# Multi-layer sequence model forward pass with a hand-woven gated delta-rule layer

A Trainium2 kernel in Tile, and a series of changes to it. Each change is traced through the code, then its result is given.

The kernel runs a stack of sequence layers over 512 tokens of width 1024, and splits its float32 operands into a high and a low F32R half so that `mm3` builds a product from three matmuls. In `gdn_layer`, Python generators describe the work of each head, and `Weave` replays them in modelled time: `run` resumes the chain with the smallest start time, and the resumed code emits its instructions in that order inside `manual_schedule`. Keys set by `put` and awaited by `until`, and bank counts taken and released, keep emission within the number of slots of each tag. `weights`, `halves` and `projections` stream the weight units through three raw and three split slots, most units feeding `keys`, `values`, `queries` or `gates` of one head, the first feeding `rates` and the last ones the output projection. Tile adds the semaphores from the emitted order, so a read must be emitted after the write that it depends on.

## The inputs

The reference program's inputs, by name, type and shape:

~~~text
x: float32 [1, 512, 1024]
positions: int32 [1, 512]
norm_w: float32 [4, 1024]
final_norm_w: float32 [1024]
conv_w_in: float32 [1, 1024, 4096]
conv_w_conv: float32 [1, 3, 1024]
conv_w_out: float32 [1, 1024, 1024]
fox_w_in: float32 [1, 1024, 4104]
fox_b_f: float32 [1, 8]
fox_w_out: float32 [1, 1024, 1024]
gdn_w_in: float32 [1, 1024, 4112]
gdn_w_conv: float32 [1, 4, 3072]
gdn_a_log: float32 [1, 8]
gdn_dt_bias: float32 [1, 8]
gdn_norm_w: float32 [1, 128]
gdn_w_out: float32 [1, 1024, 1024]
swa_w_in: float32 [1, 1024, 2560]
swa_sinks: float32 [1, 16]
swa_w_out: float32 [1, 1024, 1024]
mem_2: float32 [1, 256, 1024]
g_mix_2: float32 [1, 1024]
w_in_2: float32 [1, 1024, 7176]
ml_conv_w_2: float32 [1, 4, 1024]
ml_conv_b_2: float32 [1, 1024]
ml_b_i_2: float32 [1, 4]
ml_b_f_2: float32 [1, 4]
ml_g_out_2: float32 [1, 4, 128]
g_mem_2: float32 [1, 1024]
w_mem_kv_2: float32 [1, 1024, 1024]
xa_g_q_2: float32 [1, 128]
xa_g_k_2: float32 [1, 128]
w_sb_out_2: float32 [1, 512, 1024]
w_ml_out_2: float32 [1, 512, 1024]
w_xa_out_2: float32 [1, 512, 1024]
w_o_2: float32 [1, 1024, 1024]
g_ffn_2: float32 [1, 1024]
w_up_2: float32 [1, 1024, 5632]
ff_conv_w_2: float32 [1, 3, 5632]
ff_conv_b_2: float32 [1, 5632]
w_down_2: float32 [1, 2816, 1024]
~~~

## The kernel

This version passes the check below. Parts that the changes do not touch are left out, as marked.

~~~python
import math
from collections import OrderedDict
from contextlib import ExitStack, contextmanager
import numpy as np
import concourse.bass as bass
from concourse import mybir
F32 = mybir.dt.float32
F32R = mybir.dt.float32r
BF16 = mybir.dt.bfloat16
I32 = mybir.dt.int32
AF = mybir.ActivationFunctionType
ALU = mybir.AluOpType
AX = mybir.AxisListType
PSUM = bass.MemoryType.PSUM
DRAM = bass.MemoryType.DRAM
P = 128
S = 512
D = 1024
NK = 8
NT = 4
EPS = 1e-6
NEG = -1e30
NW = 3
def fm_units(w, order):
    kk, n = w.shape
    u = w.reshape(kk // P, P, n // P, P).transpose(2, 1, 0, 3)
    u = u.reshape(n // P, P, kk)
    return u[np.asarray(order)]
def tm_units(w):
    kk, n = w.shape
    u = w.reshape(kk // 256, 2, P, n // 512, 512).transpose(3, 0, 2, 1, 4)
    return u.reshape(-1, P, 1024)
def small_units(w):
    kk, n = w.shape
    return w.reshape(kk // P, P, n).transpose(1, 0, 2).reshape(P, -1)
def head_rows(v):
    v = np.asarray(v)
    return np.tile(v, P // v.shape[0]).reshape(P, 1)
def cols_of(v):
    return np.asarray(v).reshape(-1, P).T
def rep_of(v):
    v = np.asarray(v).reshape(1, -1)
    return np.broadcast_to(v, (P, v.shape[1]))
def pack(inp):
    g = {k: np.asarray(v) for k, v in inp.items()}
    out = OrderedDict()
    out["xT"] = np.ascontiguousarray(g["x"][0].T).reshape(NK, P, S)
    w = g["conv_w_in"][0]
    order = [b * 8 + j for j in range(8) for b in (0, 1, 2, 3)]
    out["w0"] = np.concatenate([fm_units(w, order), fm_units(g["conv_w_out"][0], range(8))])
    w = g["fox_w_in"][0]
    order = [b * 8 + j for j in range(8) for b in (0, 1, 3)]
    out["w1"] = np.concatenate([
        tm_units(w[:, 2048:3072]), fm_units(w[:, :4096], order), fm_units(g["fox_w_out"][0], range(8))])
    out["w1f"] = small_units(w[:, 4096:])
    w = g["gdn_w_in"][0]
    order = [b * 8 + j for j in range(8) for b in ((1, 2, 0, 3) if j < 6 else (1, 2, 0))] + [30, 31]
    out["w2"] = np.concatenate([
        fm_units(w[:, :4096], order),
        fm_units(g["gdn_w_out"][0], range(8))])
    ba = np.zeros((D, 40), np.float32)
# ... lines 62 to 65 left out
    out["w3"] = np.concatenate([
        tm_units(w[:, 1024:1536]), tm_units(w[:, :1024]), fm_units(w[:, 1536:], range(8)),
        fm_units(g["swa_w_out"][0], range(8))])
    out["pos"] = np.ascontiguousarray(g["positions"][0].reshape(NT, P).T)
    w = g["w_mem_kv_2"][0]
    out["w4m"] = tm_units(w)
# ... lines 72 to 131 left out
    cons = {
        "c": OrderedDict(
            ident=np.eye(P),
            ones=np.ones((P, P)),
            freq=np.tile(inv, (P, 1)),
# ... lines 137 to 167 left out
class Stream:
    def __init__(self, kb, look=NW - 1):
        self.kb, self.look = kb, look
        self.plan, self.ready, self.pos, self.done = [], [], 0, 0
        self.slot, self.unit = 0, None
    def add(self, src, n, base=0):
        for i in range(n):
            self.plan.append(src if n == 1 else src[base + i])
    def fetch(self):
# ... lines 177 to 180 left out
        raw = kb.wp.tile([P, 1024], F32, tag="raw", name=f"raw{i}", bufs=3)[:, :n]
        nc.sync.dma_start(raw, self.plan[i])
        hi = kb.wp.tile([P, 1024], F32R, tag="whi", name=f"whi{i}", bufs=NW)[:, :n]
        lo = kb.wp.tile([P, 1024], F32R, tag="wlo", name=f"wlo{i}", bufs=NW)[:, :n]
# ... lines 185 to 187 left out
    def load(self, i):
        assert i == self.done
        self.done += 1
        n = self.plan[i].shape[-1]
        raw = self.kb.wp.tile([P, 1024], F32, tag="raw", name=f"raw{i}", bufs=3)[:, :n]
        self.kb.nc.sync.dma_start(raw, self.plan[i])
        self.ready.append((raw, None))
    def upper(self, i):
        kb, (raw, _) = self.kb, self.ready[i]
        hi = kb.wp.tile([P, 1024], F32R, tag="whi", name=f"whi{i}", bufs=NW)[:, :raw.shape[1]]
        kb.nc.scalar.copy(hi, raw)
        self.ready[i] = raw, hi
    def lower(self, i):
        kb, (raw, hi) = self.kb, self.ready[i]
        lo = kb.wp.tile([P, 1024], F32R, tag="wlo", name=f"wlo{i}", bufs=NW)[:, :raw.shape[1]]
        kb.nc.vector.tensor_sub(lo, raw, hi.bitcast(F32))
        self.ready[i] = hi, lo
    def take(self):
        r = self.ready[self.pos]
        self.ready[self.pos] = None
        self.pos += 1
        return r
    def tile(self):
        if self.slot % 8 == 0:
            self.unit = self.next()
        c = slice(self.slot % 8 * P, (self.slot % 8 + 1) * P)
        self.slot += 1
        return self.unit[0][:, c], self.unit[1][:, c]
    def next(self):
        while self.done < min(self.pos + 1 + self.look, len(self.plan)):
            self.fetch()
        r = self.ready[self.pos]
        self.ready[self.pos] = None
        self.pos += 1
        return r
TPEN, FPEN = 0.4, 0.1
class Weave:
    LATENCY = {"PE": 0.25, "ACT": 0.15, "DVE": 0.12, "POOL": 0.2}
    def __init__(self, **banks):
        self.now = 0.0
        self.free_at = dict.fromkeys(self.LATENCY, 0.0)
        self.banks = {k: [0.0] * n for k, n in banks.items()}
        self.at, self.val = {}, {}
        self.chains = []
        self.busy = dict.fromkeys(self.LATENCY, 0.0)
        self.table = None
        self.loads = 0
    def begin(self, chain, rank=1, filler=False):
        c = [self.now, chain, None, rank, filler]
        self.chains.append(c)
        self.resume(c)
    def resume(self, c):
        self.now = c[0]
        c[2] = next(c[1], None)
        if c[2] is None:
            self.chains.remove(c)
    def put(self, key, val=True):
        self.at[key], self.val[key] = self.now, val
    def release(self, bank):
        self.banks[bank].append(self.now)
    def start(self, c):
        what = c[2]
        if what[0] == "until":
            return max([c[0]] + [self.at.get(k, math.inf) for k in what[1:]])
        if what[0] == "sleep":
            return c[0]
        if what[0] == "take":
            return max(c[0], min(self.banks[what[1]], default=math.inf))
        t = max(c[0], self.free_at[what[0]])
        if len(what) > 2 and what[2]:
            t = max(t, min(self.banks[what[2]], default=math.inf))
        if len(what) > 3 and what[3] != self.table:
            t += TPEN
        return t + FPEN if c[4] else t
    def run(self):
        while self.chains:
            c = min(self.chains, key=lambda c: (self.start(c) if c[2][0] in ("until", "sleep", "take") else max(self.start(c), self.free_at[c[2][0]]), c[3]))
            t = self.start(c)
            assert t < math.inf, [(c[2], c[0]) for c in self.chains]
            what = c[2]
            if what[0] == "until":
                c[0] = t
            elif what[0] == "sleep":
                c[0] = t + what[1]
            elif what[0] == "take":
                self.banks[what[1]].remove(min(self.banks[what[1]]))
                c[0] = t
            else:
                t -= FPEN if c[4] else 0.0
                if len(what) > 2 and what[2]:
                    self.banks[what[2]].remove(min(self.banks[what[2]]))
                if len(what) > 3 and what[3] != self.table:
                    self.table = what[3]
                    self.loads += 1
                    t += 1.28 - TPEN
                end = t + what[1]
                self.free_at[what[0]] = end
                self.busy[what[0]] += what[1]
                c[0] = end + (0.0 if c[4] else self.LATENCY[what[0]])
            self.resume(c)
class KB:
    def __init__(self, ctx, tc, aps, off, coff):
        self.ctx, self.tc, self.nc, self.aps = ctx, tc, tc.nc, aps
        self.off, self.coff = off, coff
        pool = lambda *a, **k: ctx.enter_context(tc.tile_pool(*a, **k))
        self.cp = pool(name="cp", bufs=1)
        self.wp = pool(name="wp", bufs=4)
        self.ap = pool(name="ap", bufs=1)
        self.gs = pool(name="gs", bufs=2)
        self.pj = pool(name="pj", bufs=3, space=PSUM)
        self.uid = 0
        self.lp = self.sp = self.pa = self.stage = None
        self.stage = ("pa", 4)
        nc = self.nc
        a = aps["cols"]
        self.cols = self.cp.tile([P, a.shape[1]], F32, name="cols")
        nc.scalar.dma_start(self.cols, a)
        self.cons = {}
        self.load_cons("c", self.cp)
        self.ident = self.con("ident")
        self.ones = self.con("ones")
        self.nhalf = self.cp.tile([P, 16], F32, name="nhalf")
        nc.gpsimd.memset(self.nhalf, -0.5)
        self.W = Stream(self)
        self.dp = pool(name="dp", bufs=1, space=DRAM)
        self.identb = self.cp.tile([P, P], BF16, name="identb")
        nc.vector.tensor_copy(self.identb, self.ident)
    def load_cons(self, grp, pool):
        a = self.aps[grp]
        t = pool.tile([P, -(-a.shape[1] // 16) * 16], F32, name=f"cons_{grp}")[:, :a.shape[1]]
        self.nc.gpsimd.dma_start(t, a)
        self.cons[grp] = t
    def col(self, key, j=None):
        o, n = self.off[key]
        return self.cols[:, o:o + n] if j is None else self.cols[:, o + j:o + j + 1]
    def con(self, key):
        grp, o, n = self.coff[key]
        return self.cons[grp][:, o:o + n]
    def n(self, s):
        self.uid += 1
        return f"{s}{self.uid}"
    @contextmanager
    def scope(self, cons=None, banks=5):
        old = self.lp, self.sp, self.pa, self.stage
        with ExitStack() as c:
            self.stage = ("pa", banks)
            if banks:
                self.pa = c.enter_context(self.tc.tile_pool(name=self.n("pa"), bufs=banks, space=PSUM))
            self.lp = c.enter_context(self.tc.tile_pool(name=self.n("lp"), bufs=2))
            self.sp = c.enter_context(self.tc.tile_pool(name=self.n("sp"), bufs=4))
# ... lines 338 to 341 left out
    def big(self, name, dt=F32, bufs=2, shape=None):
        shape = list(shape or [P, S])
        if len(shape) > 2 or shape[1] % 16 == 0:
            return self.lp.tile(shape, dt, tag=name, name=self.n(name), bufs=bufs)
        n = shape[1]
        return self.lp.tile([shape[0], -(-n // 16) * 16], dt, tag=name, name=self.n(name), bufs=bufs)[:, :n]
    def glob(self, name, dt=F32, bufs=1):
        return self.ap.tile([P, S], dt, tag=name, name=self.n(name), bufs=bufs)
    def small(self, shape, name, bufs=4, dt=F32):
        return self.sp.tile(shape, dt, tag=name, name=self.n(name), bufs=bufs)
    def acc(self, name="pj"):
        return self.pj.tile([P, S], F32, tag="pj", name=self.n(name))
    def att(self, name="pa"):
        tag, bufs = self.stage
        return self.pa.tile([P, S], F32, tag=tag, name=self.n(name), bufs=bufs)
    def mm3(self, out, a, b, start, stop):
        nc = self.nc
        (ah, al), (bh, bl) = a, b
        nc.tensor.matmul(out, ah, bh, start=start, stop=False)
        nc.tensor.matmul(out, ah, bl, start=False, stop=False)
        self.last = nc.tensor.matmul(out, al, bh, start=False, stop=stop)
# ... lines 363 to 374 left out
    def fm(self, h, nk=NK):
        wh, wl = self.W.next()
        ps = self.acc()
        for k in range(nk):
            c = slice(k * P, (k + 1) * P)
            self.mm3(ps, (wh[:, c], wl[:, c]), h[k], k == 0, k == nk - 1)
        return ps
    def fm_tiles(self, h):
        ps = self.acc()
        for k in range(len(h)):
            self.mm3(ps, self.W.tile(), h[k], k == 0, k == len(h) - 1)
        return ps
# ... lines 387 to 399 left out
    def norm_begin(self):
        self.h, self.sq = [], None
# ... lines 402 to 413 left out
    def rstd_col(self, sq, n, scale=None, nt=NT):
# ... lines 415 to 418 left out
        m = self.gs.tile([P, NT], F32, tag="ms", name=self.n("ms"))
# ... lines 420 to 425 left out
        rc = self.gs.tile([P, 16], F32, tag="rcol", name=self.n("rcol"), bufs=3)[:, :NT]
        nc.gpsimd.tensor_tensor(rc[:, :nt], m[:, :nt], self.nhalf[:, :nt], ALU.pow)
        return rc
    def col_bcast(self, rc, name):
        nc = self.nc
        dg = self.glob("sq")
        for t in range(NT):
            nc.vector.tensor_scalar_mul(dg[:, t * P:(t + 1) * P], self.ident, rc[:, t:t + 1])
        ps = self.att("bc")
        nc.tensor.matmul(ps, self.ones, dg, start=True, stop=True)
        b = self.glob(name)
        nc.scalar.copy(b, ps)
        return b
    def norm_end(self):
        self.rc = self.rstd_col(self.sq, D)
        self.rb = self.col_bcast(self.rc, "rb")
    def silu_z(self, bufs=3):
        nc = self.nc
        zps = self.fm(self.h)
        z = self.big("z", bufs=bufs)
        nc.vector.tensor_mul(z, zps, self.rb)
        nc.scalar.activation(z, z, AF.Silu)
        return z
    def silu_z_tanh(self, bufs=3):
        nc = self.nc
        zps = self.fm(self.h)
        z = self.big("z", bufs=bufs)
        nc.vector.scalar_tensor_tensor(z, zps, 0.5, self.rb, ALU.mult, ALU.mult)
        t = self.big("zt", bufs=2)
        nc.scalar.activation(t, z, AF.Tanh)
        nc.vector.scalar_tensor_tensor(z, t, 1.0, z, ALU.add, ALU.mult)
        return z
    def gate(self, y, z, col=None):
        nc = self.nc
        gg = self.big("gg", bufs=1)
        if col is None:
            nc.vector.tensor_mul(gg, y, z)
        else:
            nc.vector.scalar_tensor_tensor(gg, y, col, z, ALU.mult, ALU.mult)
        return self.split(gg, "g")
    def load_x(self, k):
        x = self.glob("x", bufs=3)
        self.nc.sync.dma_start(x, self.x[k])
        return x
    def out_proj(self, g, gain, scale=None, done={}):
        nc = self.nc
        self.norm_begin()
        new = [None] * NK
        for m in range(NK):
            x = self.load_x(m)
            if scale is not None:
                nc.vector.scalar_tensor_tensor(x, x, self.col("nwf", m), scale, ALU.mult, ALU.mult)
            ps = done[m] if m in done else self.fm_tiles(g)
            nc.vector.tensor_add(x, ps, x)
            if gain is None:
                nc.sync.dma_start(self.aps["out"][m], x)
                continue
            new[m] = self.dp.tile([P, S], F32, name=self.n("xd"), tag="xd", bufs=16)
            nc.sync.dma_start(new[m], x)
            if gain == "nwf":
                self.norm_chunk_final(x, m)
            else:
                self.norm_chunk(x, self.col(gain, m))
        self.x = new
# ... lines 490 to 516 left out
    def bcast_rows(self, rows, n, name):
        nc = self.nc
        d = self.dp.tile([n, S], F32, name=self.n(name))
        nc.gpsimd.dma_start(d, rows)
        def get(r, bufs=2):
            b = self.big(name, bufs=bufs)
            nc.sync.dma_start(b, d[r:r + 1, :].to_broadcast([P, S]))
            return b
        return get
    def small_fm(self, n, h):
        hi, lo = self.W.next()
        ps = self.acc()
        for k in range(NK):
            c = slice(k * n, (k + 1) * n)
            self.mm3(ps[:n, :], (hi[:, c], lo[:, c]), h[k], k == 0, k == NK - 1)
        return ps
    def fox_layer(self):
# ... lines 534 to 536 left out
        H = 8
# ... lines 538 to 542 left out
        def values(half):
            ps = self.tm(h)
            for t in range(NT):
                v[half][t] = self.big("v", bufs=8)
                nc.scalar.activation(v[half][t], ps[t], AF.Copy, scale=rc[:, t:t + 1])
# ... lines 548 to 604 left out
    def neg_log_sigmoid(self, x, n):
        nc = self.nc
        a = self.big("la", bufs=1)
        nc.scalar.activation(a[:n], x[:n], AF.Abs)
        nc.scalar.preload_act_table_set("natural_log_exp_and_others")
        nc.scalar.activation(a[:n], a[:n], AF.Exp, scale=-1.0)
        nc.scalar.activation(a[:n], a[:n], AF.Ln, bias=1.0)
        nc.vector.tensor_scalar_min(x[:n], x[:n], 0.0)
        nc.vector.tensor_sub(a[:n], a[:n], x[:n])
        return a
    def conv_taps(self, u, key, j, n, name="y", bias=None, bufs=2):
        nc = self.nc
        y = self.big(name, bufs=bufs)
# ... lines 618 to 624 left out
    def t4(self, src, name, dst=None):
        ps = self.att(name)
        for t in range(NT):
            c = slice(t * P, (t + 1) * P)
            self.nc.tensor.transpose(ps[:, c], src[:, c], self.ident)
        return ps
    def sumsq4(self, ps, name, tmp="sqs"):
        nc = self.nc
        s = self.big(tmp, bufs=1)
        nc.scalar.activation(s, ps, AF.Square)
        r = self.small([P, NT], name)
        nc.vector.tensor_reduce(r, s.rearrange("p (t d) -> p t d", t=NT), AX.X, ALU.add)
        return r
    def rsqrt_small(self, r, scale, eps, name, n=NT):
        nc = self.nc
        m = self.small([P, n], name + "m")
        nc.vector.tensor_scalar(m, r, scale, eps, ALU.mult, ALU.add)
        o = self.small([P, n], name)
        nc.gpsimd.tensor_tensor(o, m, self.nhalf[:, :n], ALU.pow)
        return o
    def gdn_layer(self):
        nc = self.nc
        h, W = self.h, self.W
        H, NZ, NO = 8, 2, 3
        blk = [slice(t * P, (t + 1) * P) for t in range(NT)]
        v4 = lambda a: a.rearrange("p (t d) -> p t d", t=NT)
        strict = self.con("strict").unsqueeze(1).to_broadcast([P, NT, P])
        causT = self.con("causT").unsqueeze(1).to_broadcast([P, NT, P])
        us = [self.big(f"u{i}", bufs=1, shape=[P, S + 3]) for i in range(2)]
        for u in us:
            nc.gpsimd.memset(u[:, 0:3], 0.0)
        wv = self.weave = Weave(pj=3, pa=2, pb=1, po=1, pc=1, bi=1, ui=1, w=NW - (W.done - W.pos), raw=3, u=2, z=2, heads=3, y0=3, y1=3, y2=3, d=3)
        g = [None] * H
        uq = list(us)
        def bank(tag, bufs, name):
            self.stage = (tag, bufs)
            return self.att(name)
        def t4(src, tag, bufs, name):
            self.stage = (tag, bufs)
            return self.t4(src, name)
        def norm():
            yield "sleep", 1.5
            yield "PE", 0.95, "pa"
            ps = bank("pa", 2, "ms")
            for t in range(NT):
                nc.tensor.matmul(ps[:, t:t + 1], self.sq[:, blk[t]], self.ones[:, 0:1], start=True, stop=True)
            yield "DVE", 0.15
            m = self.gs.tile([P, NT], F32, tag="ms", name=self.n("ms"))
            nc.vector.tensor_scalar(m, ps[:, :NT], 1.0 / D, EPS, ALU.mult, ALU.add)
            wv.release("pa")
            yield "POOL", 1.2
            rc = self.gs.tile([P, 16], F32, tag="rcol", name=self.n("rcol"), bufs=3)[:, :NT]
            nc.gpsimd.tensor_tensor(rc, m, self.nhalf[:, :NT], ALU.pow)
            self.rc = rc
            yield "DVE", 0.8
            dg = self.glob("sq")
            for t in range(NT):
                nc.vector.tensor_scalar_mul(dg[:, blk[t]], self.ident, rc[:, t:t + 1])
            yield "PE", 0.95, "pa"
            ps = bank("pa", 2, "bc")
            nc.tensor.matmul(ps, self.ones, dg, start=True, stop=True)
            yield "ACT", 0.6
            self.rb = self.glob("rb")
            nc.scalar.copy(self.rb, ps)
            wv.release("pa")
            wv.put("rb")
        def rates(bps):
            yield "until", "rb"
            yield "DVE", 0.7
            rows = self.big("E", shape=[40, S])
            xb = self.big("E")
            nc.vector.tensor_mul(xb[:40], bps[:40], self.rb[:40])
            wv.release("pj")
            nc.gpsimd.memset(rows, 0.0)
            A = slice(32, 40)
            nc.vector.tensor_scalar_add(xb[A], xb[A], self.col("gdt")[A])
            yield "ACT", 5.5, None, "exp"
            nc.scalar.activation(rows[:8], xb[:8], AF.Tanh, scale=0.5)
            la, lb = self.big("Gb", bufs=3), xb
            nc.scalar.activation(la[A], xb[A], AF.Abs)
            nc.scalar.preload_act_table_set("natural_log_exp_and_others")
            nc.scalar.activation(la[A], la[A], AF.Exp, scale=-1.0)
            nc.scalar.activation(la[A], la[A], AF.Ln, bias=1.0)
            ea = self.small([P, 1], "ea")
            nc.scalar.activation(ea[A], self.col("gal")[A], AF.Exp)
            yield "DVE", 4.0
            nc.vector.tensor_scalar(rows[:8], rows[:8], 0.5, 0.5, ALU.mult, ALU.add)
            nc.vector.tensor_scalar_max(lb[A], xb[A], 0.0)
            nc.vector.tensor_add(lb[A], lb[A], la[A])
            nc.vector.tensor_scalar(lb[A], lb[A], ea[A], -1.0, ALU.mult, ALU.mult)
            for t in range(NT):
                nc.vector.tensor_tensor_scan(rows[A, blk[t]], self.ones[A], lb[A, blk[t]], 0.0, ALU.mult, ALU.add)
            self.Gb = self.bcast_rows(rows[A], H, "Gb")
            wv.put("Gb")
            yield "PE", 0.35, "pa"
            gps = bank("pa", 2, "gc")
            for t in range(NT):
                nc.tensor.transpose(gps[:, t * 40:(t + 1) * 40], rows[:, blk[t]], self.ident[:40, :40])
            yield "DVE", 0.7
            gc = self.small([P, NT, 40], "cols", 1)
            nc.vector.tensor_copy(gc, gps[:, :NT * 40].rearrange("p (t c) -> p t c", t=NT))
            wv.release("pa")
            ng = self.small([P, NT, H], "ng", 1)
            nc.vector.tensor_scalar_mul(ng, gc[:, :, 32:40], -1.0)
            nb = self.small([P, NT, H], "nb", 1)
            nc.vector.tensor_scalar_mul(nb, gc[:, :, 0:8], -1.0)
            yield "ACT", 0.2, None, "exp"
            nbe = self.small([P, NT, H], "nbe", 1)
            nc.scalar.activation(nbe, gc[:, :, 32:40], AF.Exp)
            yield "DVE", 0.15
            nc.vector.tensor_mul(nbe, nbe, nb)
            wv.put("rates", (gc, ng, nb, nbe))
        def conv_silu(ps, i, hd):
            yield "until", "rb"
            yield "take", f"y{i}"
            yield "DVE", 0.65, "u"
            u = uq.pop(0)
            nc.vector.tensor_mul(u[:, 3:], ps, self.rb)
            wv.release("pj")
            key = "gw"
            j = i * 8 + hd
            y = self.big(f"y{i}", bufs=3)
            yield "DVE", 0.5
            nc.vector.tensor_scalar_mul(y, u[:, 0:S], self.col(f"{key}0", j))
            for t in range(1, 4):
                yield "DVE", 0.71
                nc.vector.scalar_tensor_tensor(y, u[:, t:t + S], self.col(f"{key}{t}", j), y, ALU.mult, ALU.add)
            yield "ACT", 0.6, None, "silu"
            nc.scalar.activation(y, y, AF.Silu)
            return y, u
        def give(u):
            uq.append(u)
            wv.release("u")
        def keys(ps, hd):
            kT, u = yield from conv_silu(ps, 1, hd)
            sq = u[:, 3:]
            yield "take", "heads"
            yield "PE", 0.5, "pa"
            kps = t4(kT, "pa", 2, "kt")
            ssk = self.small([P, NT], "ssk", 2)
            yield "ACT", 0.6
            nc.scalar.activation(sq, kps, AF.Square)
            yield "DVE", 0.65
            nc.vector.tensor_reduce(ssk, v4(sq), AX.X, ALU.add)
            give(u)
# ... lines 770 to 799 left out
            X = yield from self.block_inverses(dc)
# ... lines 801 to 805 left out
            E = yield from self.unit_inverse_T(dc, X)
# ... lines 807 to 814 left out
            for t in range(NT):
# ... lines 816 to 833 left out
                if t < NT - 1:
                    yield "PE", 0.25, "pc"
                    ds_ps = bank("pc", 1, "ds")
                    nc.tensor.matmul(ds_ps[:, :P], kn[:, c], vn, start=True, stop=True)
                yield "PE", 0.25 if t == 0 else 0.5
                if t > 0:
                    nc.tensor.matmul(ops[:, c], qd[:, c], Sx, start=True, stop=False)
                nc.tensor.matmul(ops[:, c], At[:, c], vn, start=t == 0, stop=True)
                if t < NT - 1:
                    Sn = self.small([P, P], "S", 2)
# ... lines 844 to 846 left out
                    else:
                        yield "DVE", 0.3
                        nc.vector.scalar_tensor_tensor(Sn, Sx, eg[:, t:t + 1], ds_ps[:, :P], ALU.mult, ALU.add)
                    wv.release("pc")
                    Sx = Sn
                wv.begin(squares(ops, so, c, hd, t), hd + 2)
            yield "until", *[("so", hd, t) for t in range(NT)]
            yield "DVE", 0.1
            m = self.small([P, NT], "rom", 2)
            nc.vector.scalar_tensor_tensor(m, so, 1.0 / P, e2, ALU.mult, ALU.add)
            yield "POOL", 1.2
            ro = self.small([P, NT], "ro", 2)
# ... lines 859 to 861 left out
            for t in range(NT):
                nc.scalar.activation(on[:, blk[t]], ops[:, blk[t]], AF.Copy, scale=ro[:, t:t + 1])
            wv.release("po")
            for b in ("heads", "d", "y0", "y1", "y2"):
                wv.release(b)
            yield "PE", 0.5, "pc"
            ot = t4(on, "pc", 1, "ot")
            if hd < H - NZ:
                yield "until", ("z", hd)
                yield from gated(ot, wv.val["z", hd], hd, self.col("gon"))
                wv.release("pc")
                wv.release("z")
            else:
                yield "ACT", 0.6
                o = self.big("o", bufs=NZ)
                nc.scalar.activation(o, ot, AF.Copy, scale=self.col("gon"))
                wv.release("pc")
                wv.put(("o", hd), o)
        def gated(y, z, hd, col=None):
            yield "DVE", 0.7
            gg = self.big("gg", bufs=1)
            if col is None:
# ... lines 884 to 888 left out
            nc.scalar.copy(hi, gg)
            yield "DVE", 0.65
            nc.vector.tensor_sub(lo, gg, hi.bitcast(F32))
            g[hd] = hi, lo
            wv.put(("g", hd))
        def squares(ops, so, c, hd, t):
            yield "ACT", 0.4
            jk = self.small([P, P], "jk", 1)
            nc.scalar.activation(jk, ops[:, c], AF.Square, accum_out=so[:, t:t + 1])
            wv.put(("so", hd, t))
        def decays(hd):
            yield "until", "rates"
            yield "take", "d"
            gc, ng, nb, nbe = wv.val["rates"]
            G = self.Gb(hd, 3)
            dc, dT = self.big("dc", bufs=3), self.big("dT", bufs=3)
            yield "sleep", 2.5
            yield "POOL", 1.3
            nc.gpsimd.tensor_sub(v4(dc), strict, v4(G))
            yield "POOL", 1.3
            nc.gpsimd.tensor_add(v4(dT), causT, v4(G))
            yield "DVE", 0.1
            kd = self.small([P, NT], "kd")
            nc.vector.tensor_add(kd, v4(G)[:, :, P - 1], ng[:, :, hd])
            yield "ACT", 3.4, None, "exp"
            nc.scalar.activation(kd, kd, AF.Exp)
            for t in range(NT):
                nc.scalar.activation(dc[:, blk[t]], dc[:, blk[t]], AF.Exp, bias=gc[:, t, 32 + hd:33 + hd])
                nc.scalar.activation(dT[:, blk[t]], dT[:, blk[t]], AF.Exp, bias=ng[:, t, hd:hd + 1])
            nc.scalar.activation(G, G, AF.Exp)
            yield "POOL", 0.4
            eg = self.small([P, NT], "eg")
            nc.gpsimd.tensor_copy(eg, v4(G)[:, :, P - 1])
            wv.put(("d", hd), (dc, dT, kd, eg, G))
        def values(ps, hd):
            vT, u = yield from conv_silu(ps, 2, hd)
            give(u)
            yield "until", "rates"
            gc = wv.val["rates"][0]
            yield "PE", 0.5, "pa"
            vps = t4(vT, "pa", 2, "vt")
            yield "ACT", 1.2
            for t in range(NT):
                nc.scalar.activation(vT[:, blk[t]], vps[:, blk[t]], AF.Copy, scale=gc[:, t, hd:hd + 1])
            wv.release("pa")
            wv.put(("v", hd), vT)
        def queries(ps, hd):
# ... lines 936 to 953 left out
            for t in range(NT):
                nc.tensor.matmul(kq[:, blk[t]], knT[:, blk[t]], qT[:, blk[t]], start=True, stop=True)
            yield "DVE", 0.65
            At = dT
            nc.vector.tensor_mul(At, kq, dT)
            wv.release("pa")
            yield "POOL", 1.3
            nc.gpsimd.tensor_mul(qT, qT, G)
            wv.put(("q", hd), (At, qT, e2))
        def gates(ps, hd):
            yield "until", "rb"
            yield "take", "z"
            yield "DVE", 0.65
            z = self.big("z", bufs=2)
            nc.vector.tensor_mul(z, ps, self.rb)
            wv.release("pj")
            yield "ACT", 0.6, None, "silu"
            nc.scalar.activation(z, z, AF.Silu)
            wv.put(("z", hd), z)
            if hd >= H - NZ:
                yield "until", ("o", hd)
                yield from gated(wv.val["o", hd], z, hd)
                wv.release("z")
        todo = [(f, hd) for hd in range(H) for f in ((keys, values, queries, gates) if hd < H - NZ else (keys, values, queries))]
        todo += [(gates, hd) for hd in range(H - NZ, H)]
        first = W.pos
        def weights():
            for i in range(W.done, first + len(todo) + 1 + NO + 2):
                yield "take", "raw"
                W.load(i)
                wv.begin(halves(i), 1)
        def halves(i):
            yield "sleep", 4.0
            n = W.plan[i].shape[-1] / 1024
            yield "ACT", 0.1 + 0.87 * n, "w"
            W.upper(i)
            yield "DVE", 0.1 + 1.08 * n
            W.lower(i)
            wv.release("raw")
            wv.put(("w", i))
        def projections():
            for n, (f, hd) in enumerate([(rates, None)] + todo):
                i = first + n
                if i >= loaded:
                    yield "until", ("w", i)
                wh, wl = W.take()
                m = 40 if f is rates else P
                yield "take", "pj"
                ps = self.acc()
                for k in range(NK):
                    yield "PE", 0.70
                    c = slice(k * m, (k + 1) * m)
                    self.mm3(ps[:m, :], (wh[:, c], wl[:, c]), h[k], k == 0, k == NK - 1)
                wv.release("w")
                if f is rates:
                    wv.begin(rates(ps), 0)
                else:
                    if f is keys:
                        wv.begin(decays(hd), hd + 2)
                    wv.begin(f(ps, hd), hd + 2)
            for m in range(NO):
                wv.begin(outs(m, first + len(todo) + 1 + m), 21 + m, True)
        def outs(m, i):
            yield "until", ("w", i)
            wh, wl = W.take()
            yield "take", "pj"
            outp[m] = ps = self.acc()
            for k in range(H):
                yield "until", ("g", k)
                yield "PE", 0.70
                self.mm3(ps, (wh[:, blk8[k]], wl[:, blk8[k]]), g[k], k == 0, k == H - 1)
            wv.release("w")
        outp = {}
        blk8 = [slice(k * P, (k + 1) * P) for k in range(H)]
        loaded = W.done
        E = mybir.EngineType
        with self.tc.manual_schedule(engines={E.PE, E.Activation, E.DVE, E.Pool, E.SP}):
            wv.begin(weights(), 1)
            wv.begin(norm(), 0)
            wv.begin(projections(), 20, True)
            wv.run()
        print("weave: gdn", round(wv.now, 1), {k: round(v, 1) for k, v in wv.busy.items()})
        self.stage = ("pa", 2)
        self.out_proj(g, "nw3", done=outp)
    def block_inverses(self, N):
        nc = self.nc
        B = 16
        v4 = lambda a: a.rearrange("p (t d) -> p t d", t=NT)
        yield "ACT", 1.0
        d1 = self.small([P, NT, 2, B], "d1", 1)
        for r in range(4):
            c = slice(32 * r, 32 * r + 32)
            nc.scalar.copy(d1[c].rearrange("p t a b -> p t (a b)"), v4(N)[c, :, c])
        yield "DVE", 0.4
        half = self.con("half").rearrange("p (a b) -> p a b", a=2).unsqueeze(1).to_broadcast([P, NT, 2, B])
        nc.vector.tensor_mul(d1, d1, half)
        d2 = self.small([P, NT, B], "d2", 2)
        nc.vector.tensor_add(d2, d1[:, :, 0], d1[:, :, 1])
        dd = self.dp.tile([P, NT * B], F32, name=self.n("dd"), tag="dd", bufs=2)
        nc.sync.dma_start(dd, d2.rearrange("p t b -> p (t b)"))
        lb = self.small([P, B, NT, B], "lb", 1)
        src = dd.rearrange("(b i) f -> b (i f)", i=B).unsqueeze(1).to_broadcast([P // B, B, B * NT * B])
        nc.sync.dma_start(lb.rearrange("p i t j -> p (i t j)"), src)
        yield "POOL", 0.4
        X = self.small([P, NT, B], "X", 2)
        nc.gpsimd.tensor_copy(X, self.con("e16").unsqueeze(1).to_broadcast([P, NT, B]))
        tmp = self.small([P, NT, B], "tmp", 2)
        yield "sleep", 5.0
        for j in range(B - 1):
            yield "DVE", 0.51
            n = B - 1 - j
            for a in (slice(0, 2), slice(2, 4)):
                nc.vector.tensor_mul(tmp[:, a, :n], lb[:, j + 1:, a, j].rearrange("p i t -> p t i"), X[:, a, j:j + 1].to_broadcast([P, 2, n]))
            for a in (slice(0, 2), slice(2, 4)):
                nc.vector.tensor_add(X[:, a, j + 1:], X[:, a, j + 1:], tmp[:, a, :n])
        return X
    def unit_inverse_T(self, N, X):
        nc, wv = self.nc, self.weave
        v4 = lambda a: a.rearrange("p (t d) -> p t d", t=NT)
        def bank(name):
            self.stage = ("pb", 1)
            return self.att(name)
        yield "POOL", 1.1
        off = self.small([P, S], "off", 1)
        nc.gpsimd.tensor_mul(v4(off), v4(N), self.con("off16").unsqueeze(1).to_broadcast([P, NT, P]))
        for s in (16, 32, 64):
            X2 = self.big("E", shape=[P, NT, P]) if s == 64 else self.small([P, NT, 2 * s], f"X{2 * s}", 1)
            if s == 16:
                yield "DVE", 0.65
                full = self.small([P, S], "full", 1)
                nb = P // s
                nc.vector.tensor_mul(full.rearrange("p (t b i) -> p t b i", t=NT, i=s), X.unsqueeze(2).to_broadcast([P, NT, nb, s]),
                                     self.con(f"bd{s}").rearrange("p (b i) -> p b i", i=s).unsqueeze(1).to_broadcast([P, NT, nb, s]))
                yield "PE", 0.5, "pb"
                self.stage = ("pb", 1)
                ps = self.t4(full, "Dt")
                yield "ACT", 0.6
                Dm = self.small([P, S], "Dm", 1)
                nc.scalar.copy(Dm, ps)
                wv.release("pb")
                yield "PE", 0.95, "pb"
                zp = bank("z")
                z = self.small([P, NT * s], "zt", 1)
# ... lines 1097 to 1099 left out
                nc.scalar.copy(z, zp[:, :NT * s])
                wv.release("pb")
                yield "ACT", 0.3
                nc.scalar.activation(X2[:, :, :s], X, AF.Copy, scale=self.con(f"even{s}"))
                yield "PE", 0.95, "pb"
                ep = bank("e")
                for t in range(NT):
                    nc.tensor.matmul(ep[:, t * s:(t + 1) * s], Dm[:, t * P:(t + 1) * P], z[:, t * s:(t + 1) * s], start=True, stop=True)
                yield "DVE", 0.25
                ev = ep[:, :NT * s].rearrange("p (t c) -> p t c", t=NT)
# ... lines 1110 to 1140 left out
            X = X2
        return X.rearrange("p t c -> p (t c)")
    def rope_tables(self):
        nc = self.nc
        with ExitStack() as c:
            tp = c.enter_context(self.tc.tile_pool(name="rope", bufs=1))
            pi = tp.tile([P, NT], I32, name="pos_i")
            nc.gpsimd.dma_start(pi, self.aps["pos"])
            pf = tp.tile([P, NT], F32, name="pos_f")
            nc.vector.tensor_copy(pf, pi)
            ang = tp.tile([P, NT, 32], F32, name="ang")
# ... lines 1152 to 1156 left out
            for name, quarter in (("sin", 0.0), ("cos", 0.25)):
                k = tp.tile([P, NT, 32], F32, name=f"k_{name}")
                r = self.cp.tile([P, NT, 32], F32, name=f"rope_{name}")
# ... lines 1160 to 1170 left out
    def swa_layer(self):
# ... lines 1172 to 1181 left out
        nc.vector.tensor_scalar_mul(sr[:, :, :32], sr[:, :, 32:], -1.0)
        def rope(ps, t, n, outs):
            p3 = ps.rearrange("p (n d) -> p n d", n=n)
            a, b = self.big("ra", F32, 1, [P, n, 64]), self.big("rb", F32, 1, [P, n, 64])
            bc = lambda v: v.unsqueeze(1).to_broadcast([P, n, v.shape[1]])
            nc.vector.tensor_mul(a, p3, bc(cr[:, t]))
            nc.vector.tensor_mul(b[:, :, :32], p3[:, :, 32:], bc(sr[:, t, :32]))
            nc.vector.tensor_mul(b[:, :, 32:], p3[:, :, :32], bc(sr[:, t, 32:]))
            for o in outs:
                nc.vector.tensor_add(o, a, b)
# ... lines 1192 to 1294 left out
    def norm_chunk_final(self, x, m):
        nc = self.nc
        if m == 0:
            self.gg = self.cp.tile([P, 32], F32, name="gg_mix")[:, :NK]
# ... lines 1299 to 1308 left out
    def norm_end_final(self):
        nc = self.nc
        r1 = self.rstd_col(self.sq, D)
        r2 = self.rstd_col(self.sq2, D, r1)
        rc = self.gs.tile([P, 16], F32, tag="rcol", name=self.n("rcol"), bufs=3)[:, :NT]
        nc.vector.tensor_mul(rc, r1, r2)
        self.rc = rc
        self.rb = self.col_bcast(rc, "rb")
        self.rb1 = self.col_bcast(r1, "sqb")
    def mem_split(self, pool):
        nc = self.nc
        hi, lo = pool.tile([P, NK, 256], F32R, name="mem_hi"), pool.tile([P, NK, 256], F32R, name="mem_lo")
        self.mem_sq = ss = pool.tile([P, 256], F32, name="mem_sq")
# ... lines 1322 to 1361 left out
    def xa_heads(self):
        nc = self.nc
        out = []
        with self.scope():
            for hd in range(4):
# ... lines 1367 to 1408 left out
                y = self.yp.tile([P, S], F32, tag="y", name=self.n("y"), bufs=12)
# ... lines 1410 to 1412 left out
    def ml_heads(self):
# ... lines 1414 to 1416 left out
        H = 4
        with self.scope():
            self.stage = ("s", 3)
            ps = self.small_fm(36, h)
            A, F = slice(0, 4), slice(32, 36)
# ... lines 1422 to 1437 left out
            M = self.big("M", bufs=1, shape=[4, S])
# ... lines 1439 to 1465 left out
            for hd in range(H):
# ... lines 1467 to 1524 left out
                y = self.yp.tile([P, S], F32, tag="y", name=self.n("y"), bufs=12)
# ... lines 1526 to 1528 left out
    def sb_heads(self):
# ... lines 1530 to 1532 left out
        with self.scope():
# ... lines 1534 to 1547 left out
            for p in range(4):
# ... lines 1549 to 1553 left out
                ops = self.pa.tile([P, S], F32, tag="o", name=self.n("o"), bufs=1)
                sps = [None] * NT
                for b in reversed(range(NT)):
                    w = S - b * P
                    z2 = self.pa.tile([P, 2, S], F32, tag="z", name=self.n("z"), bufs=2)
# ... lines 1559 to 1592 left out
                y = self.yp.tile([P, S], F32, tag="y", name=self.n("y"), bufs=12)
# ... lines 1594 to 1596 left out
    def mix_layer(self):
        nc = self.nc
        with self.scope("c4", banks=0):
# ... lines 1600 to 1607 left out
            with self.scope(banks=0):
                ysp = [[self.split(y, f"y{i}", bufs=4) for y in yy] for i, yy in enumerate(ys)]
                mg = []
                for m in range(0, NK, 2):
# ... lines 1612 to 1619 left out
                    acc = [self.yp.tile([P, S], F32, tag="y", name=self.n("acc"), bufs=12) for _ in range(2)]
# ... lines 1621 to 1653 left out
def build(tc, aps, off, coff, layers=range(6)):
    with ExitStack() as ctx:
        kb = KB(ctx, tc, aps, off, coff)
        nc = tc.nc
        W = kb.W
# ... lines 1659 to 1675 left out
        for i in range(4):
            if i in layers:
                if i == 3:
                    kb.mp = ctx.enter_context(tc.tile_pool(name="mp", bufs=1))
# ... lines 1680 to 1683 left out
        if 4 in layers:
            if 3 not in layers:
                kb.mp = ctx.enter_context(tc.tile_pool(name="mp", bufs=1))
# ... lines 1687 to 1694 left out
def kernel(**inputs):
# ... lines 1696 to 1701 left out
    for k, v in arrays.items():
        aps[k] = nc.dram_tensor(f"in_{k}_dram", v.shape, mybir.dt.from_np(v.dtype), kind="ExternalInput").ap()
    aps["out"] = nc.dram_tensor("out_0_dram", (NK, P, S), F32, kind="ExternalOutput").ap()
# ... lines 1705 to 1710 left out
~~~

## The check

Each version is built for the chip and then run in the instruction-level simulator with its race detector on. The run must end, and the outputs must be finite and agree with the reference within bounds. A version can fail by a data race (a PSUM bank conflict among them), a semaphore race, a deadlock, NaN or inf, wrong values, a read of memory that it has not written, or a refusal by the build. The simulator fills memory that was never written with NaN and refuses most reads of bytes that still belong to an earlier tile. Tile gives a tile its slot at its first write; tiles of one tag take their slots in the order in which the code first writes them, while other ready work may be reordered; a deadlock over slots is found when the kernel is built.

## Change 1, to the kernel above

~~~diff
--- before.py
+++ after.py
@@ -220,7 +220,6 @@
         self.ready[self.pos] = None
         self.pos += 1
         return r
-TPEN, FPEN = 0.4, 0.1
 class Weave:
     LATENCY = {"PE": 0.25, "ACT": 0.15, "DVE": 0.12, "POOL": 0.2}
     def __init__(self, **banks):
@@ -230,8 +229,6 @@
         self.at, self.val = {}, {}
         self.chains = []
         self.busy = dict.fromkeys(self.LATENCY, 0.0)
-        self.table = None
-        self.loads = 0
     def begin(self, chain, rank=1, filler=False):
         c = [self.now, chain, None, rank, filler]
         self.chains.append(c)
@@ -254,11 +251,9 @@
         if what[0] == "take":
             return max(c[0], min(self.banks[what[1]], default=math.inf))
         t = max(c[0], self.free_at[what[0]])
-        if len(what) > 2 and what[2]:
+        if len(what) > 2:
             t = max(t, min(self.banks[what[2]], default=math.inf))
-        if len(what) > 3 and what[3] != self.table:
-            t += TPEN
-        return t + FPEN if c[4] else t
+        return t + 0.35 if c[4] else t
     def run(self):
         while self.chains:
             c = min(self.chains, key=lambda c: (self.start(c) if c[2][0] in ("until", "sleep", "take") else max(self.start(c), self.free_at[c[2][0]]), c[3]))
@@ -273,13 +268,9 @@
                 self.banks[what[1]].remove(min(self.banks[what[1]]))
                 c[0] = t
             else:
-                t -= FPEN if c[4] else 0.0
-                if len(what) > 2 and what[2]:
+                t -= 0.35 if c[4] else 0.0
+                if len(what) > 2:
                     self.banks[what[2]].remove(min(self.banks[what[2]]))
-                if len(what) > 3 and what[3] != self.table:
-                    self.table = what[3]
-                    self.loads += 1
-                    t += 1.28 - TPEN
                 end = t + what[1]
                 self.free_at[what[0]] = end
                 self.busy[what[0]] += what[1]
@@ -698,7 +689,7 @@
             nc.gpsimd.memset(rows, 0.0)
             A = slice(32, 40)
             nc.vector.tensor_scalar_add(xb[A], xb[A], self.col("gdt")[A])
-            yield "ACT", 5.5, None, "exp"
+            yield "ACT", 5.5
             nc.scalar.activation(rows[:8], xb[:8], AF.Tanh, scale=0.5)
             la, lb = self.big("Gb", bufs=3), xb
             nc.scalar.activation(la[A], xb[A], AF.Abs)
@@ -728,7 +719,7 @@
             nc.vector.tensor_scalar_mul(ng, gc[:, :, 32:40], -1.0)
             nb = self.small([P, NT, H], "nb", 1)
             nc.vector.tensor_scalar_mul(nb, gc[:, :, 0:8], -1.0)
-            yield "ACT", 0.2, None, "exp"
+            yield "ACT", 0.2
             nbe = self.small([P, NT, H], "nbe", 1)
             nc.scalar.activation(nbe, gc[:, :, 32:40], AF.Exp)
             yield "DVE", 0.15
@@ -747,9 +738,9 @@
             yield "DVE", 0.5
             nc.vector.tensor_scalar_mul(y, u[:, 0:S], self.col(f"{key}0", j))
             for t in range(1, 4):
-                yield "DVE", 0.71
+                yield "DVE", 0.76
                 nc.vector.scalar_tensor_tensor(y, u[:, t:t + S], self.col(f"{key}{t}", j), y, ALU.mult, ALU.add)
-            yield "ACT", 0.6, None, "silu"
+            yield "ACT", 0.6
             nc.scalar.activation(y, y, AF.Silu)
             return y, u
         def give(u):
@@ -849,8 +840,8 @@
                         nc.vector.scalar_tensor_tensor(Sn, Sx, eg[:, t:t + 1], ds_ps[:, :P], ALU.mult, ALU.add)
                     wv.release("pc")
                     Sx = Sn
-                wv.begin(squares(ops, so, c, hd, t), hd + 2)
-            yield "until", *[("so", hd, t) for t in range(NT)]
+                wv.begin(squares(ops, so, c, t), 2)
+            yield "sleep", 0.5
             yield "DVE", 0.1
             m = self.small([P, NT], "rom", 2)
             nc.vector.scalar_tensor_tensor(m, so, 1.0 / P, e2, ALU.mult, ALU.add)
@@ -891,11 +882,10 @@
             nc.vector.tensor_sub(lo, gg, hi.bitcast(F32))
             g[hd] = hi, lo
             wv.put(("g", hd))
-        def squares(ops, so, c, hd, t):
+        def squares(ops, so, c, t):
             yield "ACT", 0.4
             jk = self.small([P, P], "jk", 1)
             nc.scalar.activation(jk, ops[:, c], AF.Square, accum_out=so[:, t:t + 1])
-            wv.put(("so", hd, t))
         def decays(hd):
             yield "until", "rates"
             yield "take", "d"
@@ -910,7 +900,7 @@
             yield "DVE", 0.1
             kd = self.small([P, NT], "kd")
             nc.vector.tensor_add(kd, v4(G)[:, :, P - 1], ng[:, :, hd])
-            yield "ACT", 3.4, None, "exp"
+            yield "ACT", 3.4
             nc.scalar.activation(kd, kd, AF.Exp)
             for t in range(NT):
                 nc.scalar.activation(dc[:, blk[t]], dc[:, blk[t]], AF.Exp, bias=gc[:, t, 32 + hd:33 + hd])
@@ -967,7 +957,7 @@
             z = self.big("z", bufs=2)
             nc.vector.tensor_mul(z, ps, self.rb)
             wv.release("pj")
-            yield "ACT", 0.6, None, "silu"
+            yield "ACT", 0.6
             nc.scalar.activation(z, z, AF.Silu)
             wv.put(("z", hd), z)
             if hd >= H - NZ:
@@ -985,9 +975,9 @@
         def halves(i):
             yield "sleep", 4.0
             n = W.plan[i].shape[-1] / 1024
-            yield "ACT", 0.1 + 0.87 * n, "w"
+            yield "ACT", 0.1 + 0.9 * n, "w"
             W.upper(i)
-            yield "DVE", 0.1 + 1.08 * n
+            yield "DVE", 0.1 + 1.06 * n
             W.lower(i)
             wv.release("raw")
             wv.put(("w", i))
@@ -1009,10 +999,10 @@
                     wv.begin(rates(ps), 0)
                 else:
                     if f is keys:
-                        wv.begin(decays(hd), hd + 2)
-                    wv.begin(f(ps, hd), hd + 2)
+                        wv.begin(decays(hd), 2)
+                    wv.begin(f(ps, hd), 1)
             for m in range(NO):
-                wv.begin(outs(m, first + len(todo) + 1 + m), 21 + m, True)
+                wv.begin(outs(m, first + len(todo) + 1 + m), 4 + m, True)
         def outs(m, i):
             yield "until", ("w", i)
             wh, wl = W.take()
@@ -1030,7 +1020,7 @@
         with self.tc.manual_schedule(engines={E.PE, E.Activation, E.DVE, E.Pool, E.SP}):
             wv.begin(weights(), 1)
             wv.begin(norm(), 0)
-            wv.begin(projections(), 20, True)
+            wv.begin(projections(), 3, True)
             wv.run()
         print("weave: gdn", round(wv.now, 1), {k: round(v, 1) for k, v in wv.busy.items()})
         self.stage = ("pa", 2)
@@ -1060,7 +1050,7 @@
         tmp = self.small([P, NT, B], "tmp", 2)
         yield "sleep", 5.0
         for j in range(B - 1):
-            yield "DVE", 0.51
+            yield "DVE", 0.47
             n = B - 1 - j
             for a in (slice(0, 2), slice(2, 4)):
                 nc.vector.tensor_mul(tmp[:, a, :n], lb[:, j + 1:, a, j].rearrange("p i t -> p t i"), X[:, a, j:j + 1].to_broadcast([P, 2, n]))
~~~

The change removes activation-table tracking from `Weave`, alters filler penalty, step costs and chain ranks, and replaces the wait on the `("so", hd, t)` keys with a 0.5 sleep. Two things are to be checked: whether all four `squares` writes into `so` are emitted before the instruction that reads `so` into `m`, and whether each `gg` tile's last read is emitted before the next head's write of `gg`.

`wv.begin(squares(ops, so, c, t), 2)` only queues a chain. Its write, `accum_out=so[:, t:t + 1]`, is emitted when the step `yield "ACT", 0.4` is picked, and that step starts no earlier than `free_at["ACT"]`. After the fourth block the head's own chain does `yield "sleep", 0.5` and then a DVE step that reads all of `so` into `m`; it looks at DVE alone.

ACT is booked in pieces longer than 0.5: 3.4 in `decays`, 1.2 in `values`, 1.0 per unit in `halves`. On a tie at `free_at["ACT"]` the rank-1 chains go ahead of `squares` at rank 2. Once ACT is booked past the sleep and DVE is free, the read is emitted before the last column's write. Tile then has no earlier write to order it after.

For heads 0 to 5 `gated` runs while `keys` holds the single `pc` bank, released after it returns, so `gg` is used in turn. The break is `so`: the instruction for `m` reads bytes still belonging to an earlier head's tile, and a chip would use a stale sum.

Verdict: it reads memory that it has not written, or goes out of bounds.

Result: the version read memory that it had not written, or went out of bounds.

~~~text
RuntimeError: Attempt to read data for sbuf tensor sso1054_6949 (id: 1045) accessed memory that's potentially conflicting with
  - sso882_5948 (line 342, 
~~~

## Change 2, to the kernel above

~~~diff
--- before.py
+++ after.py
@@ -21,6 +21,7 @@
 EPS = 1e-6
 NEG = -1e30
 NW = 3
+NZ = 3
 def fm_units(w, order):
     kk, n = w.shape
     u = w.reshape(kk // P, P, n // P, P).transpose(2, 1, 0, 3)
@@ -54,7 +55,7 @@
         tm_units(w[:, 2048:3072]), fm_units(w[:, :4096], order), fm_units(g["fox_w_out"][0], range(8))])
     out["w1f"] = small_units(w[:, 4096:])
     w = g["gdn_w_in"][0]
-    order = [b * 8 + j for j in range(8) for b in ((1, 2, 0, 3) if j < 6 else (1, 2, 0))] + [30, 31]
+    order = [b * 8 + j for j in range(8) for b in ((1, 2, 0, 3) if j < 8 - NZ else (1, 2, 0))] + list(range(32 - NZ, 32))
     out["w2"] = np.concatenate([
         fm_units(w[:, :4096], order),
         fm_units(g["gdn_w_out"][0], range(8))])
@@ -220,7 +221,7 @@
         self.ready[self.pos] = None
         self.pos += 1
         return r
-TPEN, FPEN = 0.4, 0.1
+TPEN, FPEN = 0.4, 0.2
 class Weave:
     LATENCY = {"PE": 0.25, "ACT": 0.15, "DVE": 0.12, "POOL": 0.2}
     def __init__(self, **banks):
@@ -261,7 +262,7 @@
         return t + FPEN if c[4] else t
     def run(self):
         while self.chains:
-            c = min(self.chains, key=lambda c: (self.start(c) if c[2][0] in ("until", "sleep", "take") else max(self.start(c), self.free_at[c[2][0]]), c[3]))
+            c = min(self.chains, key=lambda c: (self.start(c), c[3]))
             t = self.start(c)
             assert t < math.inf, [(c[2], c[0]) for c in self.chains]
             what = c[2]
@@ -645,7 +646,7 @@
     def gdn_layer(self):
         nc = self.nc
         h, W = self.h, self.W
-        H, NZ, NO = 8, 2, 3
+        H, NO = 8, 3
         blk = [slice(t * P, (t + 1) * P) for t in range(NT)]
         v4 = lambda a: a.rearrange("p (t d) -> p t d", t=NT)
         strict = self.con("strict").unsqueeze(1).to_broadcast([P, NT, P])
@@ -653,7 +654,7 @@
         us = [self.big(f"u{i}", bufs=1, shape=[P, S + 3]) for i in range(2)]
         for u in us:
             nc.gpsimd.memset(u[:, 0:3], 0.0)
-        wv = self.weave = Weave(pj=3, pa=2, pb=1, po=1, pc=1, bi=1, ui=1, w=NW - (W.done - W.pos), raw=3, u=2, z=2, heads=3, y0=3, y1=3, y2=3, d=3)
+        wv = self.weave = Weave(pj=3, pa=2, pb=1, po=1, pc=1, bi=1, ui=1, w=NW - (W.done - W.pos), raw=3, u=2, z=2, heads=3, y0=3, y1=4, y2=4, d=3)
         g = [None] * H
         uq = list(us)
         def bank(tag, bufs, name):
@@ -721,16 +722,18 @@
             for t in range(NT):
                 nc.tensor.transpose(gps[:, t * 40:(t + 1) * 40], rows[:, blk[t]], self.ident[:40, :40])
             yield "DVE", 0.7
-            gc = self.small([P, NT, 40], "cols", 1)
-            nc.vector.tensor_copy(gc, gps[:, :NT * 40].rearrange("p (t c) -> p t c", t=NT))
+            gc = self.small([P, NT, 16], "cols", 1)
+            gv = gps[:, :NT * 40].rearrange("p (t c) -> p t c", t=NT)
+            nc.vector.tensor_copy(gc[:, :, 0:8], gv[:, :, 0:8])
+            nc.vector.tensor_copy(gc[:, :, 8:16], gv[:, :, 32:40])
             wv.release("pa")
             ng = self.small([P, NT, H], "ng", 1)
-            nc.vector.tensor_scalar_mul(ng, gc[:, :, 32:40], -1.0)
+            nc.vector.tensor_scalar_mul(ng, gc[:, :, 8:16], -1.0)
             nb = self.small([P, NT, H], "nb", 1)
             nc.vector.tensor_scalar_mul(nb, gc[:, :, 0:8], -1.0)
             yield "ACT", 0.2, None, "exp"
             nbe = self.small([P, NT, H], "nbe", 1)
-            nc.scalar.activation(nbe, gc[:, :, 32:40], AF.Exp)
+            nc.scalar.activation(nbe, gc[:, :, 8:16], AF.Exp)
             yield "DVE", 0.15
             nc.vector.tensor_mul(nbe, nbe, nb)
             wv.put("rates", (gc, ng, nb, nbe))
@@ -743,7 +746,7 @@
             wv.release("pj")
             key = "gw"
             j = i * 8 + hd
-            y = self.big(f"y{i}", bufs=3)
+            y = self.big(f"y{i}", bufs=4 if i else 3)
             yield "DVE", 0.5
             nc.vector.tensor_scalar_mul(y, u[:, 0:S], self.col(f"{key}0", j))
             for t in range(1, 4):
@@ -902,7 +905,7 @@
             gc, ng, nb, nbe = wv.val["rates"]
             G = self.Gb(hd, 3)
             dc, dT = self.big("dc", bufs=3), self.big("dT", bufs=3)
-            yield "sleep", 2.5
+            yield "sleep", 6.0
             yield "POOL", 1.3
             nc.gpsimd.tensor_sub(v4(dc), strict, v4(G))
             yield "POOL", 1.3
@@ -913,7 +916,7 @@
             yield "ACT", 3.4, None, "exp"
             nc.scalar.activation(kd, kd, AF.Exp)
             for t in range(NT):
-                nc.scalar.activation(dc[:, blk[t]], dc[:, blk[t]], AF.Exp, bias=gc[:, t, 32 + hd:33 + hd])
+                nc.scalar.activation(dc[:, blk[t]], dc[:, blk[t]], AF.Exp, bias=gc[:, t, 8 + hd:9 + hd])
                 nc.scalar.activation(dT[:, blk[t]], dT[:, blk[t]], AF.Exp, bias=ng[:, t, hd:hd + 1])
             nc.scalar.activation(G, G, AF.Exp)
             yield "POOL", 0.4
@@ -1032,7 +1035,6 @@
             wv.begin(norm(), 0)
             wv.begin(projections(), 20, True)
             wv.run()
-        print("weave: gdn", round(wv.now, 1), {k: round(v, 1) for k, v in wv.busy.items()})
         self.stage = ("pa", 2)
         self.out_proj(g, "nw3", done=outp)
     def block_inverses(self, N):
@@ -1057,8 +1059,8 @@
         yield "POOL", 0.4
         X = self.small([P, NT, B], "X", 2)
         nc.gpsimd.tensor_copy(X, self.con("e16").unsqueeze(1).to_broadcast([P, NT, B]))
-        tmp = self.small([P, NT, B], "tmp", 2)
-        yield "sleep", 5.0
+        tmp = self.small([P, NT, B], "tmp", 1)
+        yield "sleep", 9.5
         for j in range(B - 1):
             yield "DVE", 0.51
             n = B - 1 - j
@@ -1080,7 +1082,7 @@
             X2 = self.big("E", shape=[P, NT, P]) if s == 64 else self.small([P, NT, 2 * s], f"X{2 * s}", 1)
             if s == 16:
                 yield "DVE", 0.65
-                full = self.small([P, S], "full", 1)
+                full = self.small([P, S], "Dm", 1)
                 nb = P // s
                 nc.vector.tensor_mul(full.rearrange("p (t b i) -> p t b i", t=NT, i=s), X.unsqueeze(2).to_broadcast([P, NT, nb, s]),
                                      self.con(f"bd{s}").rearrange("p (b i) -> p b i", i=s).unsqueeze(1).to_broadcast([P, NT, nb, s]))
~~~

The change defers three heads' gates through a global `NZ`, packs `gc` into 16 columns, adds `y1` and `y2` buffers, puts `full` under tag `Dm`, and alters sleeps, `FPEN` and `tmp`. Two things are to be checked: whether the unit order in `pack` matches `todo` for every head, and whether `full` is read for the last time before `Dm` takes its only slot.

`pack` now writes block columns 1, 2, 0, 3 for `j < 8 - NZ`, that is heads 0 to 4, then 1, 2, 0 for heads 5 to 7, then `list(range(32 - NZ, 32))`, which is 29, 30, 31. Those are 3*8+5, 3*8+6 and 3*8+7, the gate blocks of the deferred heads. `todo` lists keys, values, queries, gates for `hd < H - NZ`, three functions for heads 5 to 7, then `gates` for 5, 6, 7. Both read one global `NZ` of 3 and both count 20 + 9 + 3 = 32 units, so every chain gets its own block. The packed `gc` agrees too: columns 32 to 39 land at 8 to 15, and `decays` reads `8 + hd`.

`full` is written on DVE and read by the four transposes in `self.t4(full, "Dt")`. Only in the ACT step that follows does `nc.scalar.copy(Dm, ps)` write the second `Dm` tile, whose input `ps` is those transposes' output. All accesses to `full` precede the copy in emission, and later matmuls use `Dm`. The single slot passes on without a circular wait.

Verdict: it passes the check.

Result: the version passed the check.

## Change 3, to the kernel above

~~~diff
--- before.py
+++ after.py
@@ -220,7 +220,7 @@
         self.ready[self.pos] = None
         self.pos += 1
         return r
-TPEN, FPEN = 0.4, 0.1
+TPEN, FPEN = 0.4, 0.3
 class Weave:
     LATENCY = {"PE": 0.25, "ACT": 0.15, "DVE": 0.12, "POOL": 0.2}
     def __init__(self, **banks):
@@ -645,7 +645,7 @@
     def gdn_layer(self):
         nc = self.nc
         h, W = self.h, self.W
-        H, NZ, NO = 8, 2, 3
+        H, NZ, NO = 8, 4, 3
         blk = [slice(t * P, (t + 1) * P) for t in range(NT)]
         v4 = lambda a: a.rearrange("p (t d) -> p t d", t=NT)
         strict = self.con("strict").unsqueeze(1).to_broadcast([P, NT, P])
@@ -1080,7 +1080,7 @@
             X2 = self.big("E", shape=[P, NT, P]) if s == 64 else self.small([P, NT, 2 * s], f"X{2 * s}", 1)
             if s == 16:
                 yield "DVE", 0.65
-                full = self.small([P, S], "full", 1)
+                full = self.small([P, S], "Dm", 1)
                 nb = P // s
                 nc.vector.tensor_mul(full.rearrange("p (t b i) -> p t b i", t=NT, i=s), X.unsqueeze(2).to_broadcast([P, NT, nb, s]),
                                      self.con(f"bd{s}").rearrange("p (b i) -> p b i", i=s).unsqueeze(1).to_broadcast([P, NT, nb, s]))
@@ -1088,7 +1088,7 @@
                 self.stage = ("pb", 1)
                 ps = self.t4(full, "Dt")
                 yield "ACT", 0.6
-                Dm = self.small([P, S], "Dm", 1)
+                Dm = full
                 nc.scalar.copy(Dm, ps)
                 wv.release("pb")
                 yield "PE", 0.95, "pb"
~~~

The change raises `FPEN`, sets `NZ` to 4 in `gdn_layer`, and makes `Dm` the same tile as `full`, under tag `Dm`. Two things are to be checked: whether the `w2` units that `pack` writes come in the order in which `todo` takes them, and whether the deferred `gated` chains emit each `gg` tile's last read before the next write of `gg`.

`pack` is untouched: it writes four units for each `j < 6`, three for heads 6 and 7, then blocks 30 and 31. With `NZ` at 4, `todo` lists four functions only for heads 0 to 3, three for heads 4 to 7, then `gates` for 4 to 7. Units 0 to 18 agree. Unit 19 of `w2` is block 3*8+4 = 28, the gate of head 4, while `todo[19]` is `(keys, 5)`. From there `values` of head 5 gets block 13, a key block, and `queries` gets block 21, a value block. `gates` of heads 4 and 5 get blocks 23 and 7; only the last two units, 30 and 31, agree again. Both lists hold 32 units of equal shape, so nothing stops the build or the run.

The deferred `gates` have only two `z` banks, released after `gated`, and their projections are eight 0.70 steps apart, so `gg` passes in turn. `Dm = full` is harmless as well, since the transposes read `full` before the copy overwrites it. Heads 4 to 7 are each computed in part from other projections' weights, and the output is finite but wrong.

Verdict: it gives wrong values.

Result: the version gave wrong values.

~~~text
output 0 (1, 512, 1024): relative error 1.062e+00 (under 2e-2 is asked for); farthest at (0, 25, 112): 375.94256591796875 for -358.03692626953125
~~~

## Change 4, on top of change 2

~~~diff
--- before.py
+++ after.py
@@ -21,7 +21,6 @@
 EPS = 1e-6
 NEG = -1e30
 NW = 3
-NZ = 3
 def fm_units(w, order):
     kk, n = w.shape
     u = w.reshape(kk // P, P, n // P, P).transpose(2, 1, 0, 3)
@@ -55,7 +54,7 @@
         tm_units(w[:, 2048:3072]), fm_units(w[:, :4096], order), fm_units(g["fox_w_out"][0], range(8))])
     out["w1f"] = small_units(w[:, 4096:])
     w = g["gdn_w_in"][0]
-    order = [b * 8 + j for j in range(8) for b in ((1, 2, 0, 3) if j < 8 - NZ else (1, 2, 0))] + list(range(32 - NZ, 32))
+    order = [b * 8 + j for j in range(8) for b in ((1, 2, 0, 3) if j < 6 else (1, 2, 0))] + [30, 31]
     out["w2"] = np.concatenate([
         fm_units(w[:, :4096], order),
         fm_units(g["gdn_w_out"][0], range(8))])
@@ -221,7 +220,7 @@
         self.ready[self.pos] = None
         self.pos += 1
         return r
-TPEN, FPEN = 0.4, 0.2
+TPEN, FPEN = 0.4, 0.3
 class Weave:
     LATENCY = {"PE": 0.25, "ACT": 0.15, "DVE": 0.12, "POOL": 0.2}
     def __init__(self, **banks):
@@ -262,7 +261,7 @@
         return t + FPEN if c[4] else t
     def run(self):
         while self.chains:
-            c = min(self.chains, key=lambda c: (self.start(c), c[3]))
+            c = min(self.chains, key=lambda c: (self.start(c) if c[2][0] in ("until", "sleep", "take") else max(self.start(c), self.free_at[c[2][0]]), c[3]))
             t = self.start(c)
             assert t < math.inf, [(c[2], c[0]) for c in self.chains]
             what = c[2]
@@ -646,7 +645,7 @@
     def gdn_layer(self):
         nc = self.nc
         h, W = self.h, self.W
-        H, NO = 8, 3
+        H, NZ, NO = 8, 5, 3
         blk = [slice(t * P, (t + 1) * P) for t in range(NT)]
         v4 = lambda a: a.rearrange("p (t d) -> p t d", t=NT)
         strict = self.con("strict").unsqueeze(1).to_broadcast([P, NT, P])
@@ -654,7 +653,7 @@
         us = [self.big(f"u{i}", bufs=1, shape=[P, S + 3]) for i in range(2)]
         for u in us:
             nc.gpsimd.memset(u[:, 0:3], 0.0)
-        wv = self.weave = Weave(pj=3, pa=2, pb=1, po=1, pc=1, bi=1, ui=1, w=NW - (W.done - W.pos), raw=3, u=2, z=2, heads=3, y0=3, y1=4, y2=4, d=3)
+        wv = self.weave = Weave(pj=3, pa=2, pb=1, po=1, pc=1, bi=1, ui=1, w=NW - (W.done - W.pos), raw=3, u=2, z=2, heads=3, y0=3, y1=3, y2=3, d=3)
         g = [None] * H
         uq = list(us)
         def bank(tag, bufs, name):
@@ -746,7 +745,7 @@
             wv.release("pj")
             key = "gw"
             j = i * 8 + hd
-            y = self.big(f"y{i}", bufs=4 if i else 3)
+            y = self.big(f"y{i}", bufs=3)
             yield "DVE", 0.5
             nc.vector.tensor_scalar_mul(y, u[:, 0:S], self.col(f"{key}0", j))
             for t in range(1, 4):
@@ -905,7 +904,7 @@
             gc, ng, nb, nbe = wv.val["rates"]
             G = self.Gb(hd, 3)
             dc, dT = self.big("dc", bufs=3), self.big("dT", bufs=3)
-            yield "sleep", 6.0
+            yield "sleep", 2.5
             yield "POOL", 1.3
             nc.gpsimd.tensor_sub(v4(dc), strict, v4(G))
             yield "POOL", 1.3
@@ -1060,7 +1059,7 @@
         X = self.small([P, NT, B], "X", 2)
         nc.gpsimd.tensor_copy(X, self.con("e16").unsqueeze(1).to_broadcast([P, NT, B]))
         tmp = self.small([P, NT, B], "tmp", 1)
-        yield "sleep", 9.5
+        yield "sleep", 5.0
         for j in range(B - 1):
             yield "DVE", 0.51
             n = B - 1 - j
@@ -1090,7 +1089,7 @@
                 self.stage = ("pb", 1)
                 ps = self.t4(full, "Dt")
                 yield "ACT", 0.6
-                Dm = self.small([P, S], "Dm", 1)
+                Dm = full
                 nc.scalar.copy(Dm, ps)
                 wv.release("pb")
                 yield "PE", 0.95, "pb"
~~~

The change restores the fixed `w2` order, the three-deep `y1` and `y2`, the shorter sleeps and the earlier selection key, sets `NZ` to 5 in `gdn_layer`, raises `FPEN`, and aliases `Dm` to `full`. Two things are to be checked: whether deferred `gated` chains use the single `gg` slot one after another, and whether `todo` takes units in the order `pack` lays them out.

For heads 0 to 2, `keys` holds the only `pc` bank from `ot` until `gated` has returned. Heads 3 to 7 are deferred: each `gates` takes one of two `z` banks and gives it back after `gated`, and successive projections are eight steps of 0.70 apart. One `gated` needs 0.7, a scalar copy and 0.65, so the single `gg` slot is handed from chain to chain, and `o` has `bufs=NZ`, five slots for five heads.

`pack` is back to `j < 6` and `[30, 31]`, which defers the gates of heads 6 and 7 alone. `todo`, with the local `NZ` of 5, gives four functions to heads 0 to 2 and three to heads 3 to 7. Units 0 to 14 agree. Unit 15 is block 3*8+3 = 27, the gate of head 3, but `todo[15]` is `(keys, 4)`. `values` of head 4 then gets block 12, its key block, and `queries` gets block 20, its value block. The shift lasts until units 30 and 31. Both lists count 32 units of equal shape, so the run ends, with the output computed from misplaced weights.

Verdict: it gives wrong values.

Result: the version gave wrong values.

~~~text
output 0 (1, 512, 1024): relative error 1.123e+00 (under 2e-2 is asked for); farthest at (0, 360, 657): -309.5262451171875 for 445.5239562988281
~~~
